# Double-buffered interleave of two fp32 arrays on VectorE with hand-placed semaphores: ordering of the final trip, which weaves into freed input tiles

A Trainium2 kernel in Tile, reviewed for correctness before it was run.

## The reference

~~~python
import numpy as np
def setup_inputs():
    batch, seq, dim = 32, 256, 1024
    return {
        "x": np.random.randn(batch, seq, dim).astype(np.float32),
        "y": np.random.randn(batch, seq, dim).astype(np.float32),
    }
def reference(x: np.ndarray, y: np.ndarray) -> np.ndarray:
    batch, seq, dim = x.shape
    result = np.zeros((batch, seq, dim * 2), dtype=np.float32)
    result[..., 0::2] = x
    result[..., 1::2] = y
    return result.astype(np.float32)
import numpy as _np_drawn
_drawn = setup_inputs
def setup_inputs():
    _np_drawn.random.seed(255864058)
    return _drawn()
~~~

## The kernel before

This version failed with a data race:

~~~text
RaceCondition: Single-core race (core 0)
WRITE(xt0) without proper synchronization with prior op READ(xt0) which is DVE instruction #25, but this WRITE is only synchronized with DVE instructions through #24.
Prior Instruction I-189 : DVE TensorCopy wait:S[osem0]>=96 out=[dt.float32@ot0_set:[[8192, 128], [2, 4096]]] in=[dt.float32@xt0_set:[[8192, 128], [1, 4096]]]  update:S[woven]++1
Current Instruction I-196 : DVE TensorCopy wait:S[xsem1]>=64 out=[dt.float32@xt0_set:[[8192, 128], [2, 4096]]] in=[dt.float32@xt1_set:[[8192, 128], [1, 4096]]]  update:S[woven]++1
~~~

~~~python
import concourse.bass as bass
import concourse.tile as tile
from concourse import mybir
def _interleave(nc, x, y, out):
    P = 128
    W = 8192
    H = W // 2
    total = 1
    for s in x.shape:
        total *= s
    n = total // (P * W)
    assert n * P * W == total
    def rows(ap, names, k):
        flat = ap.rearrange("b s d -> (b s d)")
        return flat[k * names : (k + 1) * names].rearrange("(p w) -> p w", p=P)
    fp32 = mybir.dt.float32
    xt = [nc.alloc_sbuf_tensor(f"xt{b}", [P, W], fp32).ap() for b in (0, 1)]
    yt = [nc.alloc_sbuf_tensor(f"yt{b}", [P, W], fp32).ap() for b in (0, 1)]
    ot = [nc.alloc_sbuf_tensor(f"ot{b}", [P, W], fp32).ap() for b in (0, 1)]
    osem = [nc.alloc_semaphore(f"osem{b}") for b in (0, 1)]
    xsem = [nc.alloc_semaphore(f"xsem{b}") for b in (0, 1)]
    hsem = nc.alloc_semaphore("hsem")
    gsem = nc.alloc_semaphore("gsem")
    ysem = [nc.alloc_semaphore(f"ysem{b}") for b in (0, 1)]
    woven = nc.alloc_semaphore("woven")
    xs = [rows(x, P * W, k) for k in range(n)]
    ys = [rows(y, P * W, k) for k in range(n)]
    os_ = [rows(out, 2 * P * W, k) for k in range(n)]
    def woven_in(k, h):
        if k == n - 1:
            return (xt if h == 0 else yt)[(k + 1) % 2]
        return ot[h]
    lo, hi = slice(0, H), slice(H, W)
    nc.sync.dma_start(out=xt[0][:, lo], in_=xs[0][:, lo]).then_inc(xsem[0], 16)
    nc.scalar.dma_start(out=xt[0][:, hi], in_=xs[0][:, hi]).then_inc(hsem, 16)
    nc.sync.dma_start(out=yt[0][:, lo], in_=ys[0][:, lo]).then_inc(ysem[0], 16)
    nc.scalar.dma_start(out=yt[0][:, hi], in_=ys[0][:, hi]).then_inc(gsem, 16)
    nc.sync.dma_start(out=xt[1], in_=xs[1]).then_inc(xsem[1], 16)
    nc.scalar.dma_start(out=yt[1], in_=ys[1]).then_inc(ysem[1], 16)
    for k in range(n):
        b = k % 2
        for h, (eng, t, src, sem) in enumerate(
            ((nc.sync, xt, xs, xsem), (nc.scalar, yt, ys, ysem))
        ):
            eng.wait_ge(woven, 4 * k + 2 * h + 2)
            eng.dma_start(
                out=os_[k][:, h * W : (h + 1) * W], in_=woven_in(k, h)
            ).then_inc(osem[h], 16)
            if k + 2 < n:
                if h == 0:
                    eng.wait_ge(woven, 4 * k + 3)
                eng.dma_start(out=t[b], in_=src[k + 2]).then_inc(sem[b], 16)
    for k in range(n):
        b = k % 2
        for h in (0, 1):
            c = slice(h * H, (h + 1) * H)
            if h == 0:
                nc.vector.wait_ge(xsem[b], 16 * (k // 2 + 1))
            elif k == 0:
                nc.vector.wait_ge(hsem, 16)
            if 0 < k < n - 1:
                nc.vector.wait_ge(osem[h], 16 * k)
            dst = woven_in(k, h)
            nc.vector.tensor_copy(out=dst[:, 0::2], in_=xt[b][:, c]).then_inc(woven, 1)
            if h == 0:
                nc.vector.wait_ge(ysem[b], 16 * (k // 2 + 1))
            elif k == 0:
                nc.vector.wait_ge(gsem, 16)
            nc.vector.tensor_copy(out=dst[:, 1::2], in_=yt[b][:, c]).then_inc(woven, 1)
    nc.scalar.wait_ge(osem[1], 16 * n)
    used = sorted(s.num for s in [*xsem, hsem, gsem, *ysem, woven, osem[1]])
    assert used == list(range(used[0], used[-1] + 1)), used
    nc.scalar.sem_clear(range(used[0], used[-1] + 1))
    nc.sync.nop(nofuse=True).wait_op(osem[0], 16 * n, "sem-ge").then_inc(
        osem[0], -16 * n
    )
def kernel_body(tc, x, y, out):
    nc = tc.nc
    tc.close()
    tc.compile()
    _interleave(nc, x, y, out)
    blocks = nc.main_func.blocks
    for engine in (mybir.EngineType.SP, mybir.EngineType.Activation):
        opening = blocks[0].instructions
        at, moved = next(
            (b, i)
            for b in blocks[1:]
            for i in b.instructions
            if i.engine == engine and i.opcode == "DMACopy"
        )
        assert not (moved.sync_info and moved.sync_info.on_wait)
        body = at.instructions
        body.remove(moved)
        gate = next(
            n
            for n, i in enumerate(opening)
            if i.engine == engine and i.opcode == "Drain"
        )
        opening.insert(gate, moved)
        at.instructions = body
        blocks[0].instructions = opening
_INS = ['x', 'y']
_OUTS = [((32, 256, 2048), 'float32')]
def kernel(**inputs):
    import numpy as _np
    import concourse.bacc as _bacc
    import concourse.tile as _tile
    from concourse import mybir as _mybir
    from concourse.bass_utils import run_bass_kernel_spmd as _run
    nc = _bacc.Bacc("TRN2", target_bir_lowering=False, num_devices=1)
    arrays, args = {}, []
    for name in _INS:
        a = _np.ascontiguousarray(inputs[name])
        if a.dtype.kind in "iu":
            a = a.astype(_np.int64)
        arrays[f"in_{name}_dram"] = a
        args.append(nc.dram_tensor(f"in_{name}_dram", a.shape, _mybir.dt.from_np(a.dtype), kind="ExternalInput").ap())
    for i, (shape, dtype) in enumerate(_OUTS):
        dt = _mybir.dt.from_np(_np.dtype(dtype))
        args.append(nc.dram_tensor(f"out_{i}_dram", shape, dt, kind="ExternalOutput").ap())
    with _tile.TileContext(nc) as tc:
        kernel_body(tc, *args)
    r = _run(nc, [arrays], core_ids=[0])
    got = tuple(r.results[0][f"out_{i}_dram"] for i in range(len(_OUTS)))
    return got[0]
~~~

## The change

The kernel interleaves x and y element by element. It loads 4 MiB blocks into two pairs of input tiles, weaves them with stride-2 `tensor_copy` on VectorE, and stores each half from the sync and scalar queues. On the last trip the result is woven into the input tiles of the other parity, so VectorE need not wait for the previous stores to release `ot`. The change makes VectorE wait, before that last trip, until its own earlier copies have completed, so the reused tiles are no longer being read.

~~~diff
--- before.py
+++ after.py
@@ -59,8 +59,10 @@
             elif k == 0:
                 nc.vector.wait_ge(hsem, 16)
             if 0 < k < n - 1:
                 nc.vector.wait_ge(osem[h], 16 * k)
+            if k == n - 1 and h == 0:
+                nc.vector.wait_ge(woven, 4 * k)
             dst = woven_in(k, h)
             nc.vector.tensor_copy(out=dst[:, 0::2], in_=xt[b][:, c]).then_inc(woven, 1)
             if h == 0:
                 nc.vector.wait_ge(ysem[b], 16 * (k // 2 + 1))
~~~

## The check

The check is the build for the chip, then a run in the instruction-level simulator with its race detector on. The run must end, and the outputs must be finite and agree with the reference within bounds. The ways it can end:

A. it passes
B. a data race: two accesses to the same memory (SBUF, PSUM or DRAM) that nothing orders, a PSUM bank conflict among them
C. a semaphore race: a wait that different increments can meet, or an increment or clear that is not ordered with a wait and can change what the wait sees
D. deadlock or hang: instructions wait on each other for ever, whether the build finds the cycle, the simulator stops, or the run times out
E. NaN or inf turns up in an output or on the way
F. wrong values: finite, but they differ from the reference by more than the check allows
G. a read of memory that was never written or still holds another tile's data, or an access out of bounds
H. the build refuses the kernel: no space, an operand or instruction that the hardware rules do not allow, or a check of the builder such as low-precision accumulation
I. the chip stops the program with an error

## The review, before the run

Sizes: total is 8388608 and P*W is 1048576, so n = 8. Six tiles of 32 KiB take 192 KiB per partition, under the roughly 208 KiB usable.

**The reported race.** Trip k issues DVE copies 4k+1 to 4k+4. `xt[b]` is read by 4k+1 and 4k+3, and `yt[b]` by 4k+2 and 4k+4. Trip 7 writes `xt[0]` (copies 29, 30) and `yt[0]` (31, 32), which trip 6 read in copies 25 to 28. Before the change, the newest DVE progress known came through `osem[1] >= 96`. The scalar store of trip 5 behind it waited for woven 24, matching "through #24".

The added `nc.vector.wait_ge(woven, 4 * k)` waits for 28. Only VectorE increments `woven`, once per copy, and exactly 28 copies precede the wait. It therefore proves all of 25 to 28 complete, and it cannot deadlock. The `h == 0` guard suffices: the h = 1 copies follow in the same queue, and 28 already covers the `yt[0]` reads. Two waits before one copy already occur in trips 1 to 6.

**Other accesses to the reused tiles.** The last DMA into `xt[0]`/`yt[0]` is block 6. VectorE waited for it with `xsem[0] >= 64` and `ysem[0] >= 64` in trip 6. No load is issued for k >= 6 (`if k + 2 < n`). The trip 7 stores read these tiles after woven 30 and 32, the right counts.

**Input reuse.** The x reload waits for 4k+3 and the y reload for 4k+4, each the last read of that tile. Safe.

**`ot` reuse.** Trips 1 to 6 wait `osem[h] >= 16*k`, which is all stores through k-1. Trip 7 does not touch `ot`. Safe.

**Counts.** Each `xsem`/`ysem` gets four loads, reaching 64. The first-block halves on `hsem` and `gsem` are waited separately at k = 0. Loads sharing a semaphore do not overlap, because the reload follows a copy that waited for the earlier load. Stores 6 and 7 may overlap on `osem[h]`, but the only later wait is for the full total of 128.

**Hoisted DMAs.** The two moved loads carry no wait. The earlier version ran past them to copy 29.

**Values.** `out[2i] = x[i]` and `out[2i+1] = y[i]`. Half h covers input columns h*4096 onward and output columns h*8192 onward. The fp32 copies are exact, and every tile element is written before its store.

**Least trusted place: the tail.** Scalar waits `osem[1] >= 128`, then clears a range that includes `woven`. Sync also waits on `woven`, for 26 and 30 in trips 6 and 7.

The scalar side knows DVE through copy 32. DVE's last knowledge of sync comes from `xsem[1] >= 64`, a load issued in sync's trip 5. So no semaphore chain orders sync's wait for 30 before the clear. A detector that demands such a chain between a clear and every earlier wait would report it.

In time, sync has nothing between its trip 6 store and that wait. Scalar clears only after woven 32 plus the landing of a whole 4 MiB store, so sync passes long before and no hang follows. `osem[0]` is kept out of the clear and reset by sync's own `nop` after its wait.

The other cleared semaphores are waited on only by DVE before copy 32, or by scalar itself. This tail does not depend on the changed line, and the earlier run stopped before reaching it, so that run neither clears nor convicts it. The change itself closes the known race exactly.

Chances: A 68%, B 4%, C 22%, D 2%, E 0.5%, F 1%, G 0.5%, H 1.5%, I 0.5%.

Forecast: A.

## The result

The version failed with a semaphore race.

~~~text
SemaphoreRace: Activation (I-203) clears semaphore 108:woven from 32 to 0 and is not ordered after SP (I-132)'s wait for it >= 26, which this update can make false again: on hardware the wait may pass before that, after it, or never.
~~~

## The repair

A later version passed the same check. Against the failing version:

~~~diff
--- before.py
+++ after.py
@@ -17,7 +17,7 @@
     xt = [nc.alloc_sbuf_tensor(f"xt{b}", [P, W], fp32).ap() for b in (0, 1)]
     yt = [nc.alloc_sbuf_tensor(f"yt{b}", [P, W], fp32).ap() for b in (0, 1)]
     ot = [nc.alloc_sbuf_tensor(f"ot{b}", [P, W], fp32).ap() for b in (0, 1)]
-    osem = [nc.alloc_semaphore(f"osem{b}") for b in (0, 1)]
+    osem = [nc.alloc_semaphore(f"osem{b}") for b in (1, 0)][::-1]
     xsem = [nc.alloc_semaphore(f"xsem{b}") for b in (0, 1)]
     hsem = nc.alloc_semaphore("hsem")
     gsem = nc.alloc_semaphore("gsem")
@@ -69,12 +69,12 @@
             elif k == 0:
                 nc.vector.wait_ge(gsem, 16)
             nc.vector.tensor_copy(out=dst[:, 1::2], in_=yt[b][:, c]).then_inc(woven, 1)
-    nc.scalar.wait_ge(osem[1], 16 * n)
-    used = sorted(s.num for s in [*xsem, hsem, gsem, *ysem, woven, osem[1]])
+    nc.scalar.wait_ge(osem[0], 16 * n)
+    used = sorted(s.num for s in [*xsem, hsem, gsem, *ysem, woven, osem[0]])
     assert used == list(range(used[0], used[-1] + 1)), used
     nc.scalar.sem_clear(range(used[0], used[-1] + 1))
-    nc.sync.nop(nofuse=True).wait_op(osem[0], 16 * n, "sem-ge").then_inc(
-        osem[0], -16 * n
+    nc.sync.nop(nofuse=True).wait_op(osem[1], 16 * n, "sem-ge").then_inc(
+        osem[1], -16 * n
     )
 def kernel_body(tc, x, y, out):
     nc = tc.nc
~~~

## Which parts matter

Each of these was run through the same check:

- only the part of the repair at lines 20 to 20 (from `osem = [nc.alloc_semaphore(f"osem{b}") for b in (0, 1)]`) of the failing version: was refused by the build ("AssertionError: [100, 102, 103, 104, 105, 106, 107, 108] /   line 124, in kernel: kernel_body(tc, *args) /   line 83, in kernel_body: _interleave(nc, x, y, out)")
- only the part of the repair at lines 72 to 77 (from `nc.scalar.wait_ge(osem[1], 16 * n)`) of the failing version: was refused by the build ("AssertionError: [100, 102, 103, 104, 105, 106, 107, 108] /   line 124, in kernel: kernel_body(tc, *args) /   line 83, in kernel_body: _interleave(nc, x, y, out)")

## Why

The fault is in the tail, between a clear on one engine and waits on another. The scalar queue ends with `nc.scalar.wait_ge(osem[1], 16 * n)` and then `nc.scalar.sem_clear(range(used[0], used[-1] + 1))`. The cleared range contains `woven`. The sync queue also waits on `woven`, through `eng.wait_ge(woven, 4 * k + 2 * h + 2)`.

With n = 8, sync (h = 0) waits for 4k + 2. Trip 6 gives 26 and trip 7 gives 30. The message's wait "for it >= 26" is therefore trip 6's.

What scalar knows when it clears is limited:

- `osem[1]` is incremented only by scalar's own stores. Reaching 128 proves those stores landed, and scalar's last wait on `woven`, for 32, proves that all 32 VectorE copies are done.
- VectorE in turn learns about sync from `xsem`, `osem[0]` and, for the first half of block 0, `ysem[0]`. Its newest such fact is `xsem[1] >= 64` in trip 7, which needs the load of block 7. Sync issues that load in its trip 5, after its waits for 22 and 23.
- In trips 6 and 7 sync issues no loads (`if k + 2 < n`). Its two remaining stores increment `osem[0]`. VectorE's last wait on `osem[0]` is for 96, which covers stores through trip 5.

So sync's waits through 23 lie before the clear by a chain of semaphores, and 26 is the first that does not. The clear takes `woven` from 32 to 0, which can make that wait false again. The wait for 30 is equally unordered.

The added `nc.vector.wait_ge(woven, 4 * k)` is not the cause, since it teaches VectorE nothing about sync. The reported data race is no longer the failure, and the unchanged tail now is. That the earlier version held the same fault follows from its identical tail; its run reported only the data race.

The repair makes scalar wait for `osem[0]` to reach 128. That needs all eight sync stores, each issued after its own wait on `woven`, so the waits for 26 and 30 precede the clear. Scalar's own wait for 32 still covers VectorE. This is a real ordering, not a silenced check.

The other tail lines follow from that choice. `osem[0]` is now waited on and cleared by scalar, so sync must no longer decrement it; its `nop` takes over `osem[1]`. Merely adding a scalar wait on `osem[0]` would leave sync's `-16 * n` free to make that wait false (not run).

Line 20 only changes numbering. The failing version numbers `osem[0]`, `osem[1]` as 100, 101, and the cleared range must be contiguous. Reversing the allocation puts `osem[0]` at 101, next to 102 to 108. Either part alone gives `[100, 102, 103, 104, 105, 106, 107, 108]` and is refused by the assert. Those runs show that the parts must go together; they never reached the race check. That the tail swap is what orders the clear rests on the code and on the full repair passing.

## On a chip

It could do harm: if sync reached its wait for 26 or 30 only after the clear, `woven` would be 0 with no increments left, so sync would wait for ever and its remaining stores would never be issued. By the code sync has little to delay it, while the clear also waits for a 4 MiB store to land, so a loss looks unlikely. This rests on the code, the tool's words "or never" and the Trainium skill's architecture overview, which says engines run in parallel and synchronise only through semaphores; no chip run is shown.

## The review in hindsight

The review found the fault and then forecast the wrong letter. It listed sync's waits for 26 and 30, traced VectorE's last news of sync to the trip 5 load, and wrote that "no semaphore chain orders sync's wait for 30 before the clear. A detector that demands such a chain between a clear and every earlier wait would report it." That is the message, apart from 26 being the first wait caught.

The next step, "In time, sync has nothing between its trip 6 store and that wait", hence "sync passes long before and no hang follows", argues against a hang, and no run shown contradicts it. What went wrong is the weighing: with the missing chain in hand, the review still gave C only 22% and forecast A. The check states that the race detector is on, and case C names a clear that is not ordered with a wait, so an expected margin could not close the point.

The tail itself pointed the same way. It leaves `osem[0]` out of scalar's clear and lets sync reset it after sync's own wait. `woven`, on which sync also waits, had no such protection.

Noting that the earlier run "neither clears nor convicts it" was correct, but the code already decided it. The analysis of the changed wait and of the tile reuse agrees with the result: the data race did not come back.

## What to carry to other kernels

Before a semaphore is cleared, list every engine that waits on it, and find for each one's last wait a semaphore chain that ends at the clearing engine. A completion count fed only by the clearing engine's own DMAs says nothing of another queue beyond what those DMAs had themselves waited for; wait on something the other queue produces after its last wait. Do not close a missing chain with an estimate of time. When a change removes the first reported race, read the code behind it as if it had never been checked.
